# A change to a kernel

A Trainium2 kernel in raw Bass. Each change is traced through the code before it is run; then its result is given, and at the end why.

## The inputs

From the reference program:

~~~python
D_MODEL = 1024
BATCH = 1
SEQ = 2048
DEPTH = 1
DEC_BATCH = 1
DEC_SEQ = 32
PAST_LEN = 512
CHUNK = 64
PAST_CHUNKS = 8
ATT_WINDOW = PAST_CHUNKS * CHUNK
BAND = ATT_WINDOW + CHUNK
MIX_W = D_MODEL
ATT_W = MIX_W // 2
CONV_W = MIX_W - ATT_W
HEAD_DIM = 64
N_HEADS = ATT_W // HEAD_DIM
REL_CLIP = 128
N_REL = 2 * REL_CLIP + 1
CONV_WIDTH = 31
CONV_HIST = CONV_WIDTH - 1
D_FF = -(-8 * D_MODEL // (3 * 256)) * 256
PLE_DIM = 256
IN_COLS = 3 * ATT_W + 2 * CONV_W
EPS = 1e-6
NEG = -1e30
kernel_name = 'hybrid_chunk_attn_conformer_conv_step'
_drawn_inputs = setup_inputs
def setup_inputs(seed: int = 0) -> dict:
    key = jax.random.key(seed)
    ks = jax.random.split(key, 23)
    rows = min(ATT_WINDOW, PAST_LEN)
    def nrm(k, shape, scale):
        return jax.random.normal(k, shape, jnp.float32) * scale
    return {
        'x_prompt': nrm(ks[0], (BATCH, SEQ, D_MODEL), 1.0),
        'x_sample': nrm(ks[1], (DEC_BATCH, DEC_SEQ, D_MODEL), 1.0),
        'p_prompt': nrm(ks[2], (DEPTH, BATCH, SEQ, PLE_DIM), 1.0),
        'p_sample': nrm(ks[3], (DEPTH, DEC_BATCH, DEC_SEQ, PLE_DIM), 1.0),
        'cache_k': nrm(ks[4], (DEPTH, DEC_BATCH, rows, N_HEADS, HEAD_DIM), 1.0),
        'cache_v': nrm(ks[5], (DEPTH, DEC_BATCH, rows, N_HEADS, HEAD_DIM), 0.5),
        'state_conv': nrm(ks[6], (DEPTH, DEC_BATCH, CONV_HIST, CONV_W), 0.5),
        'g_mix': 1.0 + nrm(ks[7], (DEPTH, D_MODEL), 0.02),
        'w_in': nrm(ks[8], (DEPTH, D_MODEL, IN_COLS), D_MODEL ** -0.5),
        'q_gain': 1.0 + nrm(ks[9], (DEPTH, HEAD_DIM), 0.02),
        'k_gain': 1.0 + nrm(ks[10], (DEPTH, HEAD_DIM), 0.02),
        'rel_bias': nrm(ks[11], (DEPTH, N_HEADS, N_REL), 0.1),
        'conv_w': nrm(ks[12], (DEPTH, CONV_WIDTH, CONV_W), CONV_WIDTH ** -0.5),
        'conv_b': nrm(ks[13], (DEPTH, CONV_W), 0.01),
        'conv_ln_g': 1.0 + nrm(ks[14], (DEPTH, CONV_W), 0.02),
        'conv_ln_b': nrm(ks[15], (DEPTH, CONV_W), 0.01),
        'w_out': nrm(ks[16], (DEPTH, MIX_W, D_MODEL), MIX_W ** -0.5),
        'g_ffn': 1.0 + nrm(ks[17], (DEPTH, D_MODEL), 0.02),
        'w_gate_up': nrm(ks[18], (DEPTH, D_MODEL, 2 * D_FF), D_MODEL ** -0.5),
        'w_down': nrm(ks[19], (DEPTH, D_FF, D_MODEL), D_FF ** -0.5),
        'g_ple': 1.0 + nrm(ks[20], (DEPTH, D_MODEL), 0.02),
        'w_ple_gate': nrm(ks[21], (DEPTH, D_MODEL, D_MODEL), D_MODEL ** -0.5),
        'w_ple_proj': nrm(ks[22], (DEPTH, PLE_DIM, D_MODEL), PLE_DIM ** -0.5),
    }
def setup_inputs(seed=0):
    import zlib
    import numpy as np
    out = dict(_drawn_inputs(seed))
    spreads = {}
    factors = {'q_gain': 31.469,
     'rel_bias': 8.0,
     'conv_b': 7.398,
     'conv_ln_g': 6.148,
     'conv_ln_b': 25.997,
     'g_ffn': 4.444,
     'g_ple': 64.0}
    for name, (base, spread) in spreads.items():
        noise = np.random.default_rng([zlib.crc32(name.encode()), seed]).standard_normal(out[name].shape)
        drawn = base * np.exp(spread * noise) if base else spread * noise
        out[name] = __import__('jax').numpy.asarray(drawn.astype(out[name].dtype))
    for name, factor in factors.items():
        out[name] = (out[name] * factor).astype(out[name].dtype)
    return out
~~~

## The kernel

This version passes the check below. Parts that the changes do not touch are left out, as marked.

~~~python
from contextlib import ExitStack
import concourse.bass as bass
from concourse import mybir
F32 = mybir.dt.float32
F32R = mybir.dt.float32r
ACT = mybir.ActivationFunctionType
ALU = mybir.AluOpType
AX = mybir.AxisListType
P = 128
D = 1024
SEQ, DEC = 2048, 32
NT = SEQ + DEC
# ... lines 13 to 15 left out
AW = 512
CT = AW // P
HEADS, HD = 8, 64
CHUNK, PAST = 64, 512
TAPS, HIST = 31, 30
# ... lines 21 to 28 left out
V_GMIX, V_GFFN, V_GPLE, V_GQ, V_GK, V_CB, V_LG, V_LB, V_CW = 0, 8, 16, 24, 25, 26, 30, 34, 38
NVEC = V_CW + CT * TAPS
GPAD = HIST + SEQ + HIST + DEC
CW = 32
NCH = N // CW
# ... lines 34 to 36 left out
        def sb(name, shape, dt=F32, until=None):
            return (until or ctx).enter_context(nc.sbuf_tensor(name, shape, dt))
# ... lines 39 to 60 left out
def gw_load(sp, t, gw, w, ch, arrived):
    rows = t["o_g"].rearrange("(c p) n -> p c n", p=P)
    at = w * N + ch * CW if ch < NCH - 1 else w * N + ((w >> 2) * HIST + ch * CW)
    sp.dma_start(gw[:, :, ch, :], rows[:, :, bass.ds(at, HIST + CW)]).then_inc(arrived, 16)
def constants(nc, t, c, s):
    with ExitStack() as ctx:
        vec_in, raw_in, passed, cleared, filled, shaped, zeroed, high, low = (
# ... lines 68 to 73 left out
        rows = t["o_g"].rearrange("(c p) n -> p c n", p=P)
# ... lines 75 to 124 left out
def passes(nc, out, w, u, kts, first, last):
    mm = None
    for n, (kw, ku) in enumerate(kts):
        for j, (wp, up) in enumerate(((0, 0), (0, 1), (1, 0))):
            mm = nc.tensor.matmul(out, w[wp](kw), u[up](ku), start=first and n == 0 and j == 0,
                                  stop=last and n == len(kts) - 1 and j == 2)
    return mm
class WeightRing:
# ... lines 133 to 143 left out
    def high(self, act, v, pair, slot, kts):
        act.wait_ge(self.loaded[slot], pair * 16 + 16)
        act.wait_ge(self.used, v + 1)
        self.nc.scalar.activation(self.hi[:, slot, 0:kts, :], self.raw[:, slot, 0:kts, :],
                                  ACT.Copy).then_inc(self.hi_done, 1)
# ... lines 149 to 154 left out
def project(nc, t, c, s):
    NU = 20
    QK, VU, GU = 8, 8, 12
    FIN = 10
    with ExitStack() as ctx:
        def sb(name, shape, dt=F32):
            return ctx.enter_context(nc.sbuf_tensor("a_" + name, shape, dt))
        def ps(name, shape):
            return ctx.enter_context(nc.psum_tensor("a_" + name, shape, F32))
        def sem(name):
            return ctx.enter_context(nc.semaphore("a_" + name))
# ... lines 166 to 182 left out
        ps_rs = ps("ps_rs", [P, 512])
        ps_ss = ps("ps_ss", [P, 512])
        ps_bc = ps("ps_bc", [P, 2, 512])
        ps_vt = ps("ps_vt", [P, 2, 512])
        u_read = sem("u_read")
        x_in, x_hi, x_lo, x_sq, x_sum = sem("x_in"), sem("x_hi"), sem("x_lo"), sem("x_sq"), sem("x_sum")
        rs_mm, rs_sd, rs = sem("rs_mm"), sem("rs_sd"), sem("rs")
        z_out, z_sq = sem("z_out"), sem("z_sq")
        ss_mm, ss_sd, ss_r = sem("ss_mm"), sem("ss_sd"), sem("ss_r")
        bc_mm, zn_out, znh_out, znl_out = sem("bc_mm"), sem("zn_out"), sem("znh_out"), sem("znl_out")
        v_tr, v_out, vh_out, vl_out = sem("v_tr"), sem("v_out"), sem("vh_out"), sem("vl_out")
        sig_out, glu_out = sem("sig_out"), sem("glu_out")
        st_qk = [sem("st_q"), sem("st_k")]
        st_v = sem("st_v")
        st_glu = [sem("st_g0"), sem("st_g1")]
# ... lines 198 to 203 left out
        def _(sp):
# ... lines 205 to 210 left out
            sp.sem_inc(st_v, 48)
            for q in range(2):
                sp.sem_inc(st_qk[q], (32, 48)[q])
                sp.sem_inc(st_glu[q], 32)
            with sp.Fori(0, NB) as b:
                for i in range(NU):
# ... lines 217 to 223 left out
                    if FIN <= i < FIN + QK:
                        j = i - FIN
                        m, q = j // 2, j % 2
                        rows = slice(m * P, (m + 1) * P)
                        sp.wait_ge(znl_out, b * QK + (j + 1))
                        sp.dma_start(s["qk"[q] + "h"][rows, bass.ds(b * N, N)], znh[:, q, :].bitcast(F32)).then_inc(st_qk[q], 16)
                        sp.dma_start(s["qk"[q] + "l"][rows, bass.ds(b * N, N)], znl[:, q, :].bitcast(F32)).then_inc(st_qk[q], 16)
                        if q:
                            sp.dma_start(t["o_k"][rows, bass.ds(b * N, N)], zn[:, q, :]).then_inc(st_qk[q], 16)
                    if i == VU + CT:
                        sp.wait_ge(vl_out, b * CT + CT)
                        for dst, src in ((t["o_v"], vt[:, :, :]), (s["vh"], vh[:, :, :].bitcast(F32)),
                                         (s["vl"], vl[:, :, :].bitcast(F32))):
                            sp.dma_start(dst[bass.ds(b * N, N), :].rearrange("(g p) d -> p g d", p=TG),
                                         src).then_inc(st_v, 16)
                    if i > GU and i % 2:
                        m = (i - GU) // 2
                        sp.wait_ge(glu_out, b * CT + (m + 2))
                        rows, cut = slice(m * P, (m + 1) * P), N - DEC
                        sp.dma_start(t["o_g"][rows, bass.ds(b * N + HIST, cut)],
                                     glu[:, m % 2, 0:cut]).then_inc(st_glu[m % 2], 16)
                        sp.dma_start(t["o_g"][rows, bass.ds(b * N + (b >> 2) * HIST + (HIST + cut), DEC)],
                                     glu[:, m % 2, cut:N]).then_inc(st_glu[m % 2], 16)
# ... lines 247 to 253 left out
        def _(act):
# ... lines 255 to 257 left out
            def split_x(k):
                nc.scalar.activation(uh[:, k, :], x[:, k, :], ACT.Identity,
                                     scale=vec[:, V_GMIX + k:V_GMIX + k + 1]).then_inc(x_hi, 1)
            def sqrt_rs(n):
                act.wait_ge(rs_mm, n)
                nc.scalar.activation(sd[:, :], ps_rs[:, 0:N], ACT.Sqrt, scale=1.0 / D,
                                     bias=c["eps"][:, :]).then_inc(rs_sd, 1)
            ring.high(act, 0, 0, 0, KD)
# ... lines 266 to 268 left out
            ring.high(act, 1, 0, 1, KD)
            square_x(16)
            sqrt_rs(1)
            with act.Fori(0, NB) as b:
                for i in range(NU):
# ... lines 274 to 281 left out
                    ring.high(act, b * NU + (i + 2), b * (NU // 2) + (i + 2) // 2, i % 2, KD)
# ... lines 283 to 289 left out
                    if i == QK:
                        act.wait_ge(ss_mm, b * QK + QK)
                        nc.scalar.activation(sd16[:, :], ps_ss[0:16, 0:N], ACT.Sqrt, scale=1.0 / HD,
                                             bias=c["eps"][0:16, :]).then_inc(ss_sd, 1)
                        sqrt_rs(b + 2)
                    if VU < i <= VU + CT:
# ... lines 296 to 298 left out
                        nc.scalar.activation(vh[:, :, m * P:(m + 1) * P],
                                             ps_vt[0:TG, m % 2, :].rearrange("p (g d) -> p g d", g=NG),
                                             ACT.Copy).then_inc(vh_out, 1)
                    if FIN <= i < FIN + QK:
# ... lines 303 to 305 left out
                        nc.scalar.activation(znh[:, q, :], zn[:, q, :], ACT.Copy).then_inc(znh_out, 1)
# ... lines 307 to 318 left out
        def _(dve):
            def sum_x(n):
                dve.wait_ge(x_sq, n)
                nc.vector.tensor_reduce(out=ssum[:, :], in_=xsq[:, :, :].rearrange("p k n -> p n k"),
                                        axis=AX.X, op=ALU.add).then_inc(x_sum, 1)
            def split_x(n, k):
                dve.wait_ge(x_hi, n + (k + 1))
                nc.vector.scalar_tensor_tensor(ul[:, k, :], x[:, k, :], vec[:, V_GMIX + k:V_GMIX + k + 1],
                                               uh[:, k, :].bitcast(F32), ALU.mult, ALU.subtract).then_inc(x_lo, 1)
# ... lines 328 to 330 left out
            dve.sem_inc(z_out, 2)
            dve.sem_inc(glu_out, 1)
            with dve.Fori(0, NB) as b:
                for i in range(NU):
# ... lines 335 to 347 left out
                    dst = zqk[:, i, :] if i < QK else z[:, i % 2, :]
                    nc.vector.tensor_tensor(dst, acc[:, i % 2, 0:N], rstd[:, :], ALU.mult).then_inc(z_out, 1)
# ... lines 350 to 352 left out
                    if VU < i <= VU + CT:
                        m = i - 1 - VU
                        cols = slice(m * P, (m + 1) * P)
# ... lines 356 to 358 left out
                        nc.vector.tensor_tensor(vl[:, :, cols], tr, vh[:, :, cols].bitcast(F32),
                                                ALU.subtract).then_inc(vl_out, 1)
                    if FIN <= i < FIN + QK:
# ... lines 362 to 370 left out
                        nc.vector.tensor_tensor(znl[:, q, :], zn[:, q, :], znh[:, q, :].bitcast(F32),
                                                ALU.subtract).then_inc(znl_out, 1)
# ... lines 373 to 380 left out
        def _(pe):
            pe.sem_inc(ring.used, 2)
# ... lines 383 to 386 left out
            with pe.Fori(0, NB) as b:
                for i in range(NU):
# ... lines 389 to 392 left out
                    if i == 0:
                        for k in range(KD):
                            pe.wait_ge(x_lo, b * KD + (k + 1))
                            mm = passes(nc, acc[:, 0, 0:N], w, u, [(k, k)], k == 0, k == KD - 1)
                    elif i == NU - 1:
                        for k in range(KD):
                            mm = passes(nc, acc[:, i % 2, 0:N], w, u, [(k, k)], k == 0, k == KD - 1)
                            if k < KD - 1:
                                mm.then_inc(u_read, 1)
                    else:
                        mm = passes(nc, acc[:, i % 2, 0:N], w, u, [(k, k) for k in range(KD)], True, True)
                    mm.then_inc(ring.used, 1)
# ... lines 405 to 414 left out
                        if m >= 2:
                            pe.wait_ge(vl_out, b * CT + (m - 1))
                        for g in range(NG):
                            tr = nc.tensor.transpose(ps_vt[0:TG, m % 2, g * P:(g + 1) * P],
                                                     z[:, (i - 1) % 2, g * TG:(g + 1) * TG], c["ident"][:, :])
                        tr.then_inc(v_tr, 1)
                    if FIN <= i < FIN + QK:
                        j = i - FIN
                        pe.wait_ge(ss_r, b + 1)
                        if j >= 2:
                            pe.wait_ge(zn_out, b * QK + (j - 1))
                        nc.tensor.matmul(ps_bc[:, j % 2, 0:N], c["selT"][:, j, :], r16[:, :], start=True,
                                         stop=True).then_inc(bc_mm, 1)
def attend(nc, t, c, s):
    PQ, GT, WIN, PW = P, 6, 6 * P, 5 * P
    UG = 2 * HEADS
    HP = HEADS // 2
    with ExitStack() as ctx:
        def sb(name, shape, dt=F32):
            return ctx.enter_context(nc.sbuf_tensor("b_" + name, shape, dt))
        def ps(name, shape):
            return ctx.enter_context(nc.psum_tensor("b_" + name, shape, F32))
        def sem(name):
            return ctx.enter_context(nc.semaphore("b_" + name))
        bias = sb("bias", [P, HEADS, PW])
# ... lines 440 to 452 stand in the diff
        q_in = [sem(f"q_in{hp}") for hp in range(HP)]
        sc_turn, q_turn = sem("sc_turn"), sem("q_turn")
        qk_done, sc_done, ex_done, rinv_done, pn_done, tr_done = (sem(n) for n in (
# ... lines 456 to 462 stand in the diff
                    "bias0": (first - j) * P}
        FIRST = [{"g": g, "slot": g % 2, "pairs": [pair(j, 4 - 2 * g) for j in range(2)]} for g in range(2)]
        SAMPLE = {"g": 8, "slot": 0,
                  "pairs": [{"q0": 0, "j": 0, "mq": DEC, "tile0": 0, "keys": [P] * 4 + [DEC], "bias0": 0}]}
        def inner(it):
            return [{"g": it * 2 + (2 + k), "slot": k, "pairs": [pair(j, j) for j in range(2)]} for k in range(2)]
        def sections(eng, run):
            run(FIRST, 0, 0, 0)
            with eng.Fori(0, 3) as it:
                run(inner(it), it * (2 * UG) + 2 * UG, it * (2 * HP) + 2 * HP, it * 2 + 2)
            run([SAMPLE], 8 * UG, 8 * HP, 8)
        def units(groups):
# ... lines 475 to 480 stand in the diff
                return [(k, wd, 0, DEC) for k, wd in enumerate(ps_[0]["keys"])]
# ... lines 482 to 494 stand in the diff
            return d.rearrange("(c p) n -> p c n", p=P)
        block = ctx.enter_context(nc.Block())
        @block.sync
        def _(sp):
            def load_window(g):
                sl, at = g["slot"], g["g"]
                short = (2 - at) * 2 * PQ if isinstance(at, int) and at < 2 else 0
                k0 = at * (2 * PQ) - (PAST - short)
                for dst, src in ((kh, "kh"), (kl, "kl")):
                    sp.dma_start(dst[:, sl, :, short:WIN].bitcast(F32),
                                 rows(s[src])[:, :, bass.ds(k0, WIN - short)]).then_inc(win_in[sl], 16)
                for dst, src in ((vh, "vh"), (vl, "vl")):
                    sp.dma_start(dst[:, sl, short // P:GT, :].bitcast(F32),
                                 s[src][bass.ds(k0, WIN - short), :].rearrange("(t p) d -> p t d", p=P)).then_inc(win_in[sl], 16)
            def load_q(n, c0, width):
                for hp in range(HP):
                    if not (isinstance(n, int) and n == 0):
                        sp.wait_ge(qk_done, n * UG + 4 * (hp + 1) - UG)
                        sp.sem_inc(q_turn, 1)
                    for dst, src in ((qh, "qh"), (ql, "ql")):
# ... lines 515 to 523 stand in the diff
            ext = t["ext"]
            sp.dma_start(bias[:, :, :], bass.AP(ext.tensor, P - 1, [[EXT - 1, P], [P * EXT, HEADS], [1, PW]])).then_inc(bias_in, 16)
# ... lines 526 to 532 stand in the diff
                sp.wait_ge(pv_done, n * HP + HP)
            for k in range(2):
                group(k, False)
                load_window({"g": 2 + k, "slot": k})
            with sp.Fori(0, 2) as it:
                for k in range(2):
                    group(it * 2 + (2 + k), False)
                    load_window({"g": it * 2 + (4 + k), "slot": k})
            group(6, False)
            new = bass.ds(SEQ, DEC)
            for dst, name in ((kh, "kh"), (kl, "kl")):
                sp.dma_start(dst[:, 0, :, PAST:PAST + DEC].bitcast(F32), rows(s[name])[:, :, new]).then_inc(win_in[0], 16)
                sp.dma_start(dst[:, 0, :, 0:PAST].bitcast(F32),
                             s["c" + name].rearrange("p (c n) -> p c n", c=HP)).then_inc(win_in[0], 16)
            for dst, name in ((vh, "vh"), (vl, "vl")):
                sp.dma_start(dst[0:DEC, 0, 4, :].bitcast(F32), s[name][new, :]).then_inc(win_in[0], 16)
                sp.dma_start(dst[:, 0, 0:4, :].bitcast(F32),
# ... lines 550 to 556 stand in the diff
            pool.wait_ge(gw_in, 16 * NCH)
            n = 0
            for ct in range(CT):
                yc = y[:, ct, :].rearrange("p (a b) -> p a b", b=CW)
                w0 = V_CW + ct * TAPS
                nc.gpsimd.tensor_scalar(yc, gw[:, ct, :, 0:CW], vec[:, w0:w0 + 1],
                                        vec[:, V_CB + ct:V_CB + ct + 1], ALU.mult, ALU.add).then_inc(cv_step, 1)
            for k in range(1, TAPS):
                for ct in range(CT):
                    yc = y[:, ct, :].rearrange("p (a b) -> p a b", b=CW)
                    tc = tmp[:, :].rearrange("p (a b) -> p a b", b=CW)
                    wk = V_CW + ct * TAPS + k
                    pool.wait_ge(cv_step, CT + 2 * n)
                    nc.gpsimd.tensor_scalar(tc, gw[:, ct, :, k:k + CW], vec[:, wk:wk + 1], 0.0,
                                            ALU.mult, ALU.add).then_inc(cv_step, 1)
                    pool.wait_ge(cv_step, CT + 2 * n + 1)
                    nc.gpsimd.tensor_tensor(yc, yc, tc, ALU.add).then_inc(cv_step, 1)
                    n += 1
        @block.vector
        def _(dve):
            dve.wait_ge(bias_in, 16)
            nc.vector.memset(bias[0:CHUNK, :, PW - CHUNK:PW], NEG).then_inc(masked, 1)
            nc.vector.memset(bias[CHUNK:P, :, 0:CHUNK], NEG).then_inc(masked, 1)
# ... lines 580 to 606 stand in the diff
                                            ALU.mult).then_inc(pn_done, 1)
# ... lines 608 to 614 stand in the diff
                    u = us[last_of[k]]
                    wd = 2 * PQ if u["mq"] == P else DEC
# ... lines 617 to 638 stand in the diff
        def _(act):
# ... lines 640 to 649 stand in the diff
                def high(i):
                    u = us[i]
# ... lines 652 to 680 stand in the diff
        def _(pe):
            def run(groups, n0, k0, g0):
# ... lines 683 to 689 stand in the diff
                        got = 64 * 4 + 16 * 8 if mq != P else u["g"] * 32 + (64 - 32 * sl)
                        pe.wait_ge(win_in[sl], got)
                    if u["hh"] == 0 and u["j"] == 0:
# ... lines 693 to 712 stand in the diff
                    u = us[k * per]
                    todo = products(groups[u["group"]])
                    n = len(todo)
                    if part == 0:
                        pe.wait_ge(ptl_done, n0 + per * (k + 1))
                        if k >= 2:
                            pe.wait_ge(atl_done, k0 + (k - 1))
                    mm = None
                    for x in range(n * part // per, n * (part + 1) // per):
                        a, wd, q0, nq = todo[x]
                        for j, (pt, vt) in enumerate(((pth, vh), (ptl, vh), (pth, vl))):
                            mm = nc.tensor.matmul(ps_o[:, k % 2, :, q0:q0 + nq],
                                                  vt[0:wd, u["slot"], a, u["hp"] * P:(u["hp"] + 1) * P],
                                                  pt[0:wd, k % 2, a, :, q0:q0 + nq],
# ... lines 727 to 738 stand in the diff
                    values(us[-1]["quad"], part)
            sections(pe, run)
def finish(nc, t, c, s):
    OU, HF = 8, KF // 2
    HU = 2 * HF + KD
    GU = [OU, OU + HU]
    DU = [g + 2 * HF for g in GU]
    E0 = OU + 2 * HU
    NU = E0 + KD
    KE = KD + KP
    T0 = KF + KD
    NTAP = CT * TAPS
    with ExitStack() as ctx:
        def sb(name, shape, dt=F32):
            return ctx.enter_context(nc.sbuf_tensor("c_" + name, shape, dt))
        def ps(name, shape):
            return ctx.enter_context(nc.psum_tensor("c_" + name, shape, F32))
        def sem(name):
            return ctx.enter_context(nc.semaphore("c_" + name))
        ring = WeightRing(nc, ctx, "c_", HF)
        h = sb("h", [P, KD, N])
        mh, ml = (sb(n, [P, KD, N], F32R) for n in ("mh", "ml"))
        uh, ul = (sb(n, [P, KD, N], F32R) for n in ("uh", "ul"))
        hh, hl = (sb(n, [P, HF, N], F32R) for n in ("hh", "hl"))
        p = sb("p", [P, KP, N])
# ... lines 764 to 771 left out
        acc, acc_p = ps("acc", [P, 2, 512]), ps("acc_p", [P, 2, 512])
        ps_n, ps_c = ps("ps_n", [P, 512]), ps("ps_c", [P, 512])
        x_in = [sem(f"x_in{m}") for m in range(KD)]
        mix_in, p_in, p_hi, p_lo, gw_in = (sem(n) for n in ("mix_in", "p_in", "p_hi", "p_lo", "gw_in"))
        left = sem("left")
        u_hi, u_lo, sq_out, sum_out = (sem(n) for n in ("u_hi", "u_lo", "sq_out", "sum_out"))
        n_mm, n_sd, n_r = sem("n_mm"), sem("n_sd"), sem("n_r")
        sig_out, gs_out, hid_out, hid_hi, hid_lo = (sem(n) for n in (
            "sig_out", "gs_out", "hid_out", "hid_hi", "hid_lo"))
        e_out, y_out = sem("e_out"), sem("y_out")
        stored = [sem("stored0"), sem("stored1")]
        tap = sem("tap")
        cv_sum, cv_mm, cv_xc, cv_sq, cv_sd, cv_r, cv_xn, cv_aff, cv_out, cv_hi, cv_lo = (sem("cv_" + n) for n in (
            "sum", "mm", "xc", "sq", "sd", "r", "xn", "aff", "out", "hi", "lo"))
# ... lines 786 to 795 left out
        def weights(sp, u):
            kind, half, m = place(u)
            if kind == "out":
                src = t["w_out"][m * P:(m + 1) * P, :]
            elif kind == "gu":
                r = half * 2 * HF + m
                src = t["w_gu"][r * P:(r + 1) * P, :]
            elif kind == "down":
                src = t["w_down"][m * P:(m + 1) * P, half * HF * P:(half + 1) * HF * P]
            else:
                src = t["w_ple"][m * P:(m + 1) * P, :]
            ring.load(sp, src, u % 2, ktiles(u))
        def phases(eng, b, step, fstep, cut=0, peel=0, first=0):
            for u in range(OU):
                step(b, u)
            for half in range(2):
# ... lines 812 to 814 left out
                with eng.Fori(start, HF - cut // 2 - peel) as f:
# ... lines 816 to 818 left out
                for u in range(DU[half] - cut, DU[half] + KD):
# ... lines 820 to 823 left out
        def mix_load(sp, b):
            for dst, src in ((mh, "mh"), (ml, "ml")):
                sp.dma_start(dst[:, 0:CT, :].bitcast(F32),
                             s[src].rearrange("(k p) n -> p k n", p=P)[:, :, bass.ds(b * N, N)]).then_inc(mix_in, 16)
# ... lines 828 to 832 left out
        def _(sp):
# ... lines 834 to 842 left out
            for q in range(2):
                sp.sem_inc(stored[q], 16)
            def step(b, u):
                if u >= E0:
                    m = u - E0
                    sp.wait_ge(y_out, b * KD + (m + 1))
                    sp.dma_start(t["o_y"][bass.ds(b * P, P), m * N:(m + 1) * N], yo[:, m % 2, :]).then_inc(stored[m % 2], 16)
# ... lines 850 to 868 left out
            for q in range(2):
                sp.wait_ge(ring.loaded[q], 16 * (NU * NB // 2 + 2))
                sp.wait_ge(stored[q], 16 * (1 + NB * KD // 2))
# ... lines 872 to 876 left out
        def _(act):
            ring.high(act, 0, 0, 0, KD)
            ring.high(act, 1, 0, 1, KD)
            def tail(n, stage):
# ... lines 881 to 883 left out
                elif stage == "sd":
                    act.wait_ge(cv_mm, n * 2 + 2)
                    nc.scalar.activation(csd[:, :], ps_c[:, 0:N], ACT.Sqrt, scale=1.0 / AW, bias=c["eps"][:, :]).then_inc(cv_sd, 1)
                elif stage == "high":
                    act.wait_ge(cv_out, n + 1)
                    nc.scalar.activation(mh[:, CT:KD, :], cx[:, :, :], ACT.Copy).then_inc(cv_hi, 1)
                else:
                    act.wait_ge(cv_xn, n * CT + (stage + 1))
                    gain, off = (vec[:, v + stage:v + stage + 1] for v in (V_LG, V_LB))
                    nc.scalar.activation(cx[:, stage, :], y[:, stage, :], ACT.Identity, scale=gain, bias=off).then_inc(cv_aff, 1)
                    act.wait_ge(cv_aff, n * (2 * CT) + (2 * stage + 1))
                    nc.scalar.activation(y[:, stage, :], y[:, stage, :], ACT.Sigmoid, scale=gain, bias=off).then_inc(cv_aff, 1)
            def tile_out(b, u, n, m, gain):
                act.wait_ge(left, b * NU + (u + 3))
                nc.scalar.activation(uh[:, m, :], h[:, m, :], ACT.Identity,
                                     scale=vec[:, gain + m:gain + m + 1]).then_inc(u_hi, 1)
# ... lines 900 to 907 left out
            def norm(b, i):
                act.wait_ge(n_mm, b * 2 + (i + 1))
                nc.scalar.activation(sd[:, :], ps_n[:, 0:N], ACT.Sqrt, scale=1.0 / D, bias=c["eps"][:, :]).then_inc(n_sd, 1)
            def step(b, u):
                v = u + 2
                kind, half, m = place(u)
                ring.high(act, b * NU + v, b * (NU // 2) + v // 2, v % 2, ktiles(v % NU))
# ... lines 915 to 923 left out
                if u == 3:
                    act.wait_ge(p_in, b * 16 + 16)
                    nc.scalar.activation(ph[:, :, :], p[:, :, :], ACT.Copy).then_inc(p_hi, 1)
# ... lines 927 to 934 left out
                if u == E0 + 5:
                    tail(b + 1, "high")
            def fstep(b, half, f):
                n, kts = half * HF, ktiles(DU[half]) if isinstance(f, int) else KD
                ring.high(act, b * NU + f * 2 + (GU[half] + 2), b * (NU // 2) + f + (GU[half] // 2 + 1), 0, kts)
                act.wait_ge(left, b * NU + f * 2 + (GU[half] + 3))
                nc.scalar.activation(sig[:, :], g[:, :], ACT.Sigmoid).then_inc(sig_out, 1)
                ring.high(act, b * NU + f * 2 + (GU[half] + 3), b * (NU // 2) + f + (GU[half] // 2 + 1), 1, kts)
                act.wait_ge(hid_out, b * KF + f + (n + 1))
                nc.scalar.activation(hh[:, bass.ds(f, 1), :], hid[:, :].unsqueeze(1), ACT.Copy).then_inc(hid_hi, 1)
            for stage in ("square", "sd", 0, 1, 2, 3, "high"):
# ... lines 946 to 949 left out
        def _(pool):
# ... lines 951 to 954 left out
            def fstep(b, half, f):
                for j in range(2):
                    ring.low(pool, b * NU + f * 2 + (GU[half] + j + 2), j, ktiles(DU[half]) if isinstance(f, int) else KD)
# ... lines 958 to 960 left out
        def _(dve):
            dve.sem_inc(left, 2)
            dve.sem_inc(tap, 1)
            def tail(n, stage):
                if stage == "sum":
                    nc.vector.tensor_reduce(out=csum[:, :], in_=y[:, :, :].rearrange("p c n -> p n c"),
                                            axis=AX.X, op=ALU.add).then_inc(cv_sum, 1)
                elif stage == "center":
                    dve.wait_ge(cv_mm, n * 2 + 1)
                    for ct in range(CT):
                        nc.vector.scalar_tensor_tensor(y[:, ct, :], ps_c[:, 0:N], -1.0 / AW, y[:, ct, :],
                                                       ALU.mult, ALU.add).then_inc(cv_xc, 1)
                elif stage == "sum2":
                    dve.wait_ge(cv_sq, n + 1)
                    nc.vector.tensor_reduce(out=csum[:, :], in_=cx[:, :, :].rearrange("p c n -> p n c"),
                                            axis=AX.X, op=ALU.add).then_inc(cv_sum, 1)
                elif stage == "scale":
# ... lines 978 to 980 left out
                    for ct in range(CT):
                        nc.vector.tensor_tensor(y[:, ct, :], y[:, ct, :], crs[:, :], ALU.mult).then_inc(cv_xn, 1)
# ... lines 983 to 985 left out
                else:
                    dve.wait_ge(cv_hi, n + 1)
                    nc.vector.tensor_tensor(ml[:, CT:KD, :], cx[:, :, :], mh[:, CT:KD, :].bitcast(F32),
                                            ALU.subtract).then_inc(cv_lo, 1)
            def taps(b, k, n):
                for ct in range(CT):
                    yc = y[:, ct, :].rearrange("p (a b) -> p a b", b=CW)
                    dve.wait_ge(tap, b * NTAP + (n * CT + ct - CT + 2))
# ... lines 994 to 1076 left out
        def _(pe):
# ... lines 1078 to 1080 left out
            U = [lambda k: uh[:, k, :], lambda k: ul[:, k, :]]
            M = [lambda k: mh[:, k, :], lambda k: ml[:, k, :]]
            H = [lambda k: hh[:, k, :], lambda k: hl[:, k, :]]
            E = [lambda k: ph[:, k, :], lambda k: pl[:, k, :]]
            ALL = [(k, k) for k in range(KD)]
# ... lines 1086 to 1088 left out
            def first_use(b, i, out, wq):
                pe.wait_ge(u_lo, b * (2 * KD) + (KD * (i + 1) - 2))
                passes(nc, out, wq, U, ALL[:KD - 2], True, False)
                for k in range(KD - 2, KD):
                    pe.wait_ge(u_lo, b * (2 * KD) + (KD * i + k + 1))
                    mm = passes(nc, out, wq, U, [(k, k)], False, k == KD - 1)
# ... lines 1095 to 1098 left out
            def step(b, u):
# ... lines 1100 to 1106 left out
                if u == 0:
                    passes(nc, out, w(q), M, ALL[:CT], True, False)
                    pe.wait_ge(cv_lo, b + 1)
                    mm = passes(nc, out, w(q), M, ALL[CT:], False, True)
                elif kind == "out":
                    mm = passes(nc, out, w(q), M, ALL, True, True)
                elif kind == "down":
                    if m == 0:
# ... lines 1115 to 1117 left out
                        mm = passes(nc, out, w(q), H, [(HF - 1, HF - 1)], False, True)
                    else:
                        mm = passes(nc, out, w(q), H, [(k, k) for k in range(HF)], True, True)
                else:
# ... lines 1122 to 1126 left out
                    mm = first_use(b, 1, out, w(q)) if m == 0 else passes(nc, out, w(q), U, ALL, True, True)
# ... lines 1128 to 1134 left out
            def fstep(b, half, f):
                for j in range(2):
                    pe.wait_ge(ring.lo_done, b * NU + f * 2 + (GU[half] + j + 1))
                    pe.wait_ge(left, b * NU + f * 2 + (GU[half] + j + 1))
                    if isinstance(f, int) and half == j == 0:
                        mm = first_use(b, 0, acc[:, j, 0:N], w(j))
                    else:
                        mm = passes(nc, acc[:, j, 0:N], w(j), U, ALL, True, True)
# ... lines 1143 to 1149 left out
def kernel(x_prompt, x_sample, p_prompt, p_sample, cache_k, cache_v, state_conv, g_mix, w_in, q_gain, k_gain,
# ... lines 1151 to 1168 left out
    part = [wi[AW * i:AW * (i + 1)] for i in range(5)]
# ... lines 1170 to 1198 left out
    for name, shape in outs.items():
# ... lines 1200 to 1209 left out
~~~

## The check

Each version is built for the chip and then run in the instruction-level simulator with its race detector on. The run must end, and the outputs must be finite and agree with the reference within bounds. A version can fail by a data race, a semaphore race, a deadlock, NaN or inf, wrong values, a read of memory that it has not written, or a refusal by the build. The simulator fills memory that was never written with NaN and refuses most reads of bytes that still belong to an earlier tile.

## Change 1, to the kernel above

~~~diff
--- before.py
+++ after.py
@@ -440,13 +440,12 @@
         qh, ql = (sb(n, [P, HP, 2 * PQ], F32R) for n in ("qh", "ql"))
         kh, kl = (sb(n, [P, 2, HP, WIN], F32R) for n in ("kh", "kl"))
         vh, vl = (sb(n, [P, 2, GT, AW], F32R) for n in ("vh", "vl"))
-        pr = sb("pr", [P, 2, PW])
-        nmx, rsum, rinv = sb("nmx", [P, 2]), sb("rsum", [P, 2]), sb("rinv", [P, 2])
+        pr = sb("pr", [P, 3, PW])
+        nmx, rsum, rinv = sb("nmx", [P, 3]), sb("rsum", [P, 3]), sb("rinv", [P, 3])
         pth, ptl = (sb(n, [P, 2, GT, 2, 2 * PQ], F32R) for n in ("pth", "ptl"))
-        ath, atl = (sb(n, [P, HP, 2 * PQ], F32R) for n in ("ath", "atl"))
+        ath, atl = (sb(n, [P, 2, 2 * PQ], F32R) for n in ("ath", "atl"))
         tmp = sb("tmp", [P, N])
-        ps_s = ps("ps_s", [P, 2, 2, 512])
-        ps_t = ps("ps_t", [P, 1024])
+        ps_s, ps_t = ps("ps_s", [P, 3 * 512]), ps("ps_t", [P, 3 * 512])
         ps_o = ps("ps_o", [P, 2, 2, 2 * PQ])
         bias_in, masked, gw_in = sem("bias_in"), sem("masked"), sem("gw_in")
         win_in = [sem("win_in0"), sem("win_in1")]
@@ -456,7 +455,7 @@
             "qk_done", "sc_done", "ex_done", "rinv_done", "pn_done", "tr_done"))
         pth_done, ptl_done, pv_done, ath_done, atl_done = (sem(n) for n in (
             "pth_done", "ptl_done", "pv_done", "ath_done", "atl_done"))
-        stored = sem("stored")
+        stored = [sem("stored0"), sem("stored1")]
         cv_step = sem("cv_step")
         def pair(j, first):
             return {"q0": j * PQ, "j": j, "mq": PQ, "tile0": first, "keys": [P] * (j + 5 - first),
@@ -475,6 +474,9 @@
             return [{**p, "slot": g["slot"], "hp": hp, "hh": hh, "g": g["g"], "group": k, "w": sum(p["keys"]),
                      "quad": k * HP + hp}
                     for k, g in enumerate(groups) for hp in range(HP) for p in g["pairs"] for hh in range(2)]
+        def out_at(us, i):
+            per = 4 if us[0]["mq"] == P else 2
+            return i // per - 1 + 1 if i % per == per - 1 and i // per >= 1 else 0
         def products(g):
             ps_ = g["pairs"]
             if len(ps_) == 1:
@@ -482,13 +484,17 @@
             lo, lo1 = ps_[0]["tile0"], ps_[1]["tile0"]
             whole = [(a, P, 0, 2 * PQ) for a in range(lo1, 5)]
             return whole + [(a, P, 0, PQ) for a in range(lo, lo1)] + [(5, P, PQ, PQ)]
-        def pieces(u):
+        def banks(i, keys):
+            base, cut = (i % 2) * PW, 512 * (i % 2 + 1)
+            return [(base, min(cut, base + keys))] + ([(cut, base + keys)] if base + keys > cut else [])
+        def pieces(i, u):
             mq, full, q0, a = u["mq"], sum(k == P for k in u["keys"]), u["q0"], u["tile0"]
-            flat = ps_t[:, 0:full * P].rearrange("p (t q) -> p t q", q=P)[:, :, 0:mq]
+            base = (i % 2) * PW
+            flat = ps_t[:, base:base + full * P].rearrange("p (t q) -> p t q", q=P)[:, :, 0:mq]
             out = [(flat, lambda tl: tl[:, u["quad"] % 2, a:a + full, u["hh"], q0:q0 + mq])]
             if full < len(u["keys"]):
                 k = u["keys"][-1]
-                out.append((ps_t[0:k, full * P:full * P + mq],
+                out.append((ps_t[0:k, base + full * P:base + full * P + mq],
                             lambda tl: tl[0:k, u["quad"] % 2, a + full, u["hh"], q0:q0 + mq]))
             return out
         def rows(d):
@@ -515,9 +521,10 @@
                         sp.dma_start(dst[:, hp, 0:width].bitcast(F32),
                                      s[src][hp * P:(hp + 1) * P, bass.ds(c0, width)]).then_inc(q_in[hp], 16)
             def store_group(n, c0, width):
-                sp.wait_ge(atl_done, n * HP + HP)
-                for dst, src in ((s["mh"], ath), (s["ml"], atl)):
-                    sp.dma_start(rows(dst)[:, :, c0], src[:, :, 0:width].bitcast(F32)).then_inc(stored, 16)
+                for hp in range(HP):
+                    sp.wait_ge(atl_done, n * HP + (hp + 1))
+                    for dst, src in ((s["mh"], ath), (s["ml"], atl)):
+                        sp.dma_start(dst[hp * P:(hp + 1) * P, c0], src[:, hp % 2, 0:width].bitcast(F32)).then_inc(stored[hp % 2], 16)
             G = 2 * PQ
             load_q(0, 0, G)
             load_window(FIRST[0])
@@ -526,7 +533,8 @@
             for ch in range(NCH):
                 gw_load(sp, t, c["gw"], 0, ch, gw_in)
             load_window(FIRST[1])
-            sp.sem_inc(stored, 32)
+            for q in range(2):
+                sp.sem_inc(stored[q], 32)
             def group(n, last):
                 load_q(n + 1, SEQ if last else (n + 1) * G, DEC if last else G)
                 store_group(n, bass.ds(n * G, G), G)
@@ -550,7 +558,8 @@
                              s["c" + name].rearrange("p (c n) -> p c n", c=HP)).then_inc(win_in[0], 16)
             group(7, True)
             store_group(8, bass.ds(SEQ, DEC), DEC)
-            sp.wait_ge(stored, 32 * 10)
+            for q in range(2):
+                sp.wait_ge(stored[q], 32 * (1 + 9 * HP // 2))
         @block.gpsimd
         def _(pool):
             y, gw, vec = c["y"], c["gw"], c["vec"]
@@ -580,27 +589,24 @@
             def run(groups, n0, k0, g0):
                 us = units(groups)
                 last_of = {u["quad"]: i for i, u in enumerate(us)}
-                quad_done = {i: q for q, i in last_of.items()}
                 def scores(i):
-                    u, half = us[i], us[i]["w"] // 2
-                    mq, h = u["mq"], 2 * u["hp"] + u["hh"]
+                    u = us[i]
+                    mq, h, w, base = u["mq"], 2 * u["hp"] + u["hh"], u["w"], (i % 2) * PW
                     dve.wait_ge(masked, 2)
                     dve.wait_ge(qk_done, n0 + (i + 1))
-                    if i >= 2:
-                        dve.wait_ge(tr_done, n0 + (i - 1))
+                    if i >= 3:
+                        dve.wait_ge(tr_done, n0 + (i - 2))
                     dve.sem_inc(sc_turn, 1)
                     nc.vector.tensor_tensor_reduce(
-                        out=pr[0:mq, i % 2, 0:2 * half].rearrange("p (a b) -> p a b", a=2),
-                        in0=ps_s[0:mq, i % 2, :, 0:half],
-                        in1=bias[0:mq, h, u["bias0"]:u["bias0"] + 2 * half].rearrange("p (a b) -> p a b", a=2),
-                        scale=-1.0, scalar=3e38, op0=ALU.add, op1=ALU.min,
-                        accum_out=nmx[0:mq, i % 2:i % 2 + 1]).then_inc(sc_done, 1)
+                        out=pr[0:mq, i % 3, 0:w], in0=ps_s[0:mq, base:base + w],
+                        in1=bias[0:mq, h, u["bias0"]:u["bias0"] + w], scale=-1.0, scalar=3e38, op0=ALU.add,
+                        op1=ALU.min, accum_out=nmx[0:mq, i % 3:i % 3 + 1]).then_inc(sc_done, 1)
                 def normalise(i):
                     u = us[i]
-                    mq, w, q = u["mq"], u["w"], i % 2
+                    mq, w, q = u["mq"], u["w"], i % 3
                     dve.wait_ge(ex_done, n0 + (i + 1))
-                    if not (isinstance(n0, int) and n0 + i < 2):
-                        dve.wait_ge(pn_done, n0 + (i - 1))
+                    if i >= 3:
+                        dve.wait_ge(pn_done, n0 + (i - 2))
                     nc.vector.reciprocal(rinv[0:mq, q:q + 1], rsum[0:mq, q:q + 1]).then_inc(rinv_done, 1)
                     dve.wait_ge(rinv_done, n0 + (i + 1))
                     nc.vector.tensor_scalar(pr[0:mq, q, 0:w], pr[0:mq, q, 0:w], rinv[0:mq, q:q + 1], None,
@@ -608,7 +614,7 @@
                 def low(i):
                     u = us[i]
                     dve.wait_ge(pth_done, n0 + (i + 1))
-                    for src, dst in pieces(u):
+                    for src, dst in pieces(i, u):
                         last = nc.vector.tensor_tensor(dst(ptl), src, dst(pth).bitcast(F32), ALU.subtract)
                     last.then_inc(ptl_done, 1)
                 def out_low(k):
@@ -617,22 +623,20 @@
                     dve.wait_ge(ath_done, k0 + (k + 1))
                     for hh in range(2):
                         part = slice(HD * hh, HD * hh + HD)
-                        last = nc.vector.tensor_tensor(atl[part, u["hp"], 0:wd], ps_o[part, k % 2, hh, 0:wd],
-                                                       ath[part, u["hp"], 0:wd].bitcast(F32), ALU.subtract)
+                        last = nc.vector.tensor_tensor(atl[part, k % 2, 0:wd], ps_o[part, k % 2, hh, 0:wd],
+                                                       ath[part, k % 2, 0:wd].bitcast(F32), ALU.subtract)
                     last.then_inc(atl_done, 1)
                 scores(0)
                 scores(1)
                 normalise(0)
                 for i in range(len(us)):
+                    if i + 2 < len(us):
+                        scores(i + 2)
                     if i + 1 < len(us):
                         normalise(i + 1)
                     low(i)
-                    if i + 2 < len(us):
-                        scores(i + 2)
-                    if i >= 4 and i - 4 in quad_done and quad_done[i - 4] >= 0 and us[i]["mq"] == P:
-                        out_low(quad_done[i - 4])
-                    if i >= 2 and us[i]["mq"] != P and i - 2 in quad_done:
-                        out_low(quad_done[i - 2])
+                    if out_at(us, i):
+                        out_low(out_at(us, i) - 1)
                 out_low(us[-1]["quad"])
             sections(dve, run)
         @block.scalar
@@ -640,10 +644,9 @@
             def run(groups, n0, k0, g0):
                 us = units(groups)
                 last_of = {u["quad"]: i for i, u in enumerate(us)}
-                quad_done = {i: q for q, i in last_of.items()}
                 def exp(i):
                     u = us[i]
-                    mq, w, q = u["mq"], u["w"], i % 2
+                    mq, w, q = u["mq"], u["w"], i % 3
                     act.wait_ge(sc_done, n0 + (i + 1))
                     nc.scalar.activation(pr[0:mq, q, 0:w], pr[0:mq, q, 0:w], ACT.Exp, scale=-1.0,
                                          bias=nmx[0:mq, q:q + 1], accum_out=rsum[0:mq, q:q + 1]).then_inc(ex_done, 1)
@@ -652,29 +655,26 @@
                     act.wait_ge(tr_done, n0 + (i + 1))
                     if u["quad"] >= 2:
                         act.wait_ge(pv_done, k0 + (u["quad"] - 1))
-                    for src, dst in pieces(u):
+                    for src, dst in pieces(i, u):
                         last = nc.scalar.activation(dst(pth), src, ACT.Copy)
                     last.then_inc(pth_done, 1)
                 def out_high(k):
                     u = us[last_of[k]]
                     wd = 2 * PQ if u["mq"] == P else DEC
                     act.wait_ge(pv_done, k0 + (k + 1))
-                    if u["hp"] == 0:
-                        act.wait_ge(stored, g0 * 32 + 32 * (u["group"] + 1))
+                    act.wait_ge(stored[k % 2], g0 * 64 + 32 * (k // 2 + 1))
                     for hh in range(2):
                         part = slice(HD * hh, HD * hh + HD)
-                        last = nc.scalar.activation(ath[part, u["hp"], 0:wd], ps_o[part, k % 2, hh, 0:wd], ACT.Copy)
+                        last = nc.scalar.activation(ath[part, k % 2, 0:wd], ps_o[part, k % 2, hh, 0:wd], ACT.Copy)
                     last.then_inc(ath_done, 1)
                 exp(0)
                 exp(1)
                 for i in range(len(us)):
-                    high(i)
                     if i + 2 < len(us):
                         exp(i + 2)
-                    if i >= 4 and us[i]["mq"] == P and i - 4 in quad_done:
-                        out_high(quad_done[i - 4])
-                    if i >= 2 and us[i]["mq"] != P and i - 2 in quad_done:
-                        out_high(quad_done[i - 2])
+                    high(i)
+                    if out_at(us, i):
+                        out_high(out_at(us, i) - 1)
                 out_high(us[-1]["quad"])
             sections(act, run)
         @block.tensor
@@ -683,7 +683,7 @@
                 us = units(groups)
                 per = len(us) // (HP * len(groups))
                 def scores(i):
-                    u, half = us[i], us[i]["w"] // 2
+                    u = us[i]
                     part, ct = slice(HD * u["hh"], HD * u["hh"] + HD), u["hp"]
                     mq, sl, q0, at = u["mq"], u["slot"], u["q0"], u["tile0"] * P
                     if i == 0 or us[i - 1]["group"] != u["group"]:
@@ -693,20 +693,25 @@
                         pe.wait_ge(q_in[ct], u["g"] * 32 + 32)
                     if i >= 2:
                         pe.wait_ge(sc_done, n0 + (i - 1))
-                    for a in range(2):
-                        keys = slice(at + a * half, at + (a + 1) * half)
+                    parts = banks(i, u["w"])
+                    for a, z in parts[::-1] if i % 2 else parts:
+                        k0 = at - (i % 2) * PW
+                        if i and 512 <= a < 1024:
+                            pe.wait_ge(qk_done, n0 + i)
                         for j, (qt, kt) in enumerate(((qh, kh), (qh, kl), (ql, kh))):
-                            mm = nc.tensor.matmul(ps_s[0:mq, i % 2, a, 0:half], qt[part, ct, q0:q0 + mq],
-                                                  kt[part, sl, ct, keys], start=j == 0, stop=j == 2)
+                            mm = nc.tensor.matmul(ps_s[0:mq, a:z], qt[part, ct, q0:q0 + mq],
+                                                  kt[part, sl, ct, k0 + a:k0 + z], start=j == 0, stop=j == 2)
                     mm.then_inc(qk_done, 1)
                 def transposes(i):
                     u = us[i]
                     mq = u["mq"]
                     pe.wait_ge(pn_done, n0 + (i + 1))
-                    if i >= 1:
-                        pe.wait_ge(ptl_done, n0 + i)
+                    if i >= 2:
+                        pe.wait_ge(ptl_done, n0 + (i - 1))
+                    base = (i % 2) * PW
                     for k, wd in enumerate(u["keys"]):
-                        mm = nc.tensor.transpose(ps_t[0:wd, k * P:k * P + mq], pr[0:mq, i % 2, k * P:k * P + wd],
+                        mm = nc.tensor.transpose(ps_t[0:wd, base + k * P:base + k * P + mq],
+                                                 pr[0:mq, i % 3, k * P:k * P + wd],
                                                  c["ident"][0:mq, 0:mq])
                     mm.then_inc(tr_done, 1)
                 def values(k, part):
@@ -727,12 +732,12 @@
                                                   start=x == 0 and j == 0, stop=x == n - 1 and j == 2)
                     if part == per - 1:
                         mm.then_inc(pv_done, 1)
-                scores(0)
-                scores(1)
+                for i in range(3):
+                    scores(i)
                 for i in range(len(us)):
                     transposes(i)
-                    if i + 2 < len(us):
-                        scores(i + 2)
+                    if i + 3 < len(us):
+                        scores(i + 3)
                     if i >= per:
                         values(i // per - 1, i % per)
                 for part in range(per):
~~~

### Trace

1. The hunks in order.
- Allocations: `pr`, `nmx`, `rsum`, `rinv` go from 2 slots to 3; `ath`/`atl` shrink to 2 slots; `ps_s` and `ps_t` become flat `[P, 3 * 512]`.
- `stored` becomes two semaphores.
- `out_at` picks the trip for `out_high`/`out_low`.
- `banks` is new; `pieces` takes `i` and offsets `ps_t` by `(i % 2) * PW`.
- `store_group` stores per `hp`; both `stored` get 32 at the start; the final wait changes.
- VectorE: `scores` reads `ps_s[base:base + w]`, waits move to `i - 2`, loop reordered.
- ScalarE: slot `i % 3`, `stored[k % 2]` wait, `exp(i + 2)` before `high(i)`.
- TensorE: scores by bank pieces, three ahead; `transposes` waits `ptl_done` at `n0 + (i - 1)`, no longer `n0 + i`.

2. Space. PSUM: `ps_s` 3 banks, `ps_t` 3, `ps_o` 2×2×256×4 = 4096 bytes = 2 banks; total 8, as before (4+2+2). SBUF: `pr` grows 2560 bytes per partition, `ath` and `atl` shrink 2048 each. It fits.

3. Bank map. PW = 640. Slot 0 covers columns 0..640 (banks 0, 1), slot 1 covers 640..1280 (banks 1, 2). `banks(0, 640)` gives (0,512),(512,640); `banks(1, 640)` gives (640,1024),(1024,1280). Each matmul stays within a bank. Transposes are at most 128 wide at 128-aligned columns, also within a bank. Key index `k0 + a = at - base + a` starts at `at`. The inner `k0` is local to `scores`, which uses no other `k0`. Widths: FIRST group 0 has 128 and 256, group 1 has 384 and 512, inner groups 640, SAMPLE 544. Bank 1 of both tensors is shared by the two slots whenever an odd unit runs, because slot 1 always starts at column 640.

4. `stored` counts. Each quad adds 32 to `stored[hp % 2]`, 64 per group per semaphore, on top of 32. First run, k = 0: wait 32, preset. k = 2: wait 64, after the two DMAs of quad 0. First inner run, g0 = 2, k = 0: 128 + 32 = 160 = 32 + 2×64. The final 32×(1+18) = 608 = 32 + 9×64. A store on the same semaphore cannot be issued before `atl_done` of that quad, which follows the waiting `out_high`, so each wait value is met by complete DMAs only.

5. Deadlock through SP? SP runs `load_q(n + 1)` before `store_group(n)`. For n = 0, the last wait of `load_q(1)` is `qk_done >= 16`, PE `scores(15)`, issued at i = 12. `out_high(2)` stands at ScalarE i = 15 (`out_at`: 15//4 = 3, so k = 2) and needs the store of quad 0. PE reaches i = 12 needing `values(2, 0)` only after `scores(15)`; earlier needs reach `ptl_done` 10 and `sc_done` 14, none behind ScalarE i = 15. SP then passes and stores. For n = 1, `load_q(2)` needs `qk_done >= 32`, `scores(31)` at PE i = 28; `out_high(6)` at ScalarE i = 31 needs the store of quad 4, and `out_high(4)` at i = 23 needs quad 2, stored under `group(0)`. For SAMPLE, `group(7, True)` precedes it and `store_group(8)` waits only on `atl_done`. No cycle is found.

6. `pr` slots. VectorE `scores(i)` waits `tr_done >= n0 + (i - 2)`, so `transposes(i - 3)` has read slot `i % 3`. At a run boundary VectorE has already done `low(last)`, behind `pth_done` and `tr_done` of the last unit. `nmx` and `rsum` reuse follows the same chain. Those are ordered.

7. `ps_t`, same bytes. `transposes(i)` waits `ptl_done >= n0 + (i - 1)`: `low(i - 2)`, the last reader of that slot, is done. No byte overlap is unordered.

8. `ps_t`, same bank. Do the readers of unit i − 1 overlap `transposes(i)` in bank 1? Take the first run, i = 2: unit 2 is j = 1, width 256, slot 0, bank 0 only. Unit 1 sits at columns 640..768 and unit 0 at 0..128; widths up to 512 keep slot 0 in bank 0, so FIRST is clear. In the first inner run (n0 = 32), unit 0 holds columns 0..640. `high(0)` on ScalarE reads 512..640 in bank 1 after `tr_done >= 33`, on all 128 partitions. `transposes(1)` writes 640..1024 in bank 1; it waits `pn_done >= 34` only, since `i >= 2` is false. `pn_done` 34 comes from `normalise(1)`, which VectorE issues before `low(0)` and which follows `exp(1)`; ScalarE issues `exp(1)` before `high(0)`. PE between the two transposes issues `scores(3)`, waiting `sc_done >= 34`, which also precedes `high(0)`. Nothing puts `high(0)` or `low(0)` before `transposes(1)`, and nothing puts them after it. The removed `ptl_done >= n0 + i` wait was that ordering. The Trainium skill, "PSUM — Partial Sum Buffer", states that two engines on one bank and quadrant collide even at disjoint columns, and that the guard has to be by bank, not by address. The same holds in every later trip, for example i = 10: `transposes(10)` writes 512..640 while `low(9)` may read 640..1024.

9. `ps_s`, same bank. PE `scores(i)` waits `sc_done >= n0 + (i - 1)`, VectorE `scores(i - 2)`. The new wait `pe.wait_ge(qk_done, n0 + i)` orders only PE against its own previous unit, which ran on the other row tile. VectorE `scores(i - 1)` is released by that same `qk_done >= n0 + i`. In the first inner run, PE `scores(1)` writes (1024,1280), then (640,1024), while VectorE `scores(0)` reads 0..640 including bank 1, started by `qk_done >= 33`. These two start on the same count and are unordered. This comes before the conflict of step 8.

10. Accumulation bits in bank 1. Each piece's three matmuls are contiguous on PE, with `start` on the first; a later `start` in the bank clears bits only and leaves data. Values would be right if there were no collision.

11. `ps_o` against `out_at`: `values(k, 0)` waits `atl_done >= k0 + (k - 1)`. At PE i = 12 (k = 2) that is `out_low(0)`, VectorE i = 7. `out_high(0)` at ScalarE i = 7 needs `pv_done` 1, from `values(0, 3)` at PE i = 7, which needs nothing later than `ptl_done` 6, `sc_done` 9 and `pn_done` 8. The chain resolves. The last quad but one is covered at i = 31, the last after the loop.

12. Weighing. Space, counts and byte-level orderings close, and no deadlock appears. The shared middle bank of `ps_s` and `ps_t` is written by TensorE while VectorE or ScalarE reads the other slot's columns, with no wait either way, from the first 640-wide unit on. The forecast is a PSUM bank conflict, first at PE `scores(1)` against VectorE `scores(0)` in the first inner run.

Verdict before the run: it fails with a data race (chance of passing: 22 in 100).

### Result

The version failed with a data race.

~~~text
PsumBankConflict: PSUM bank conflict (core 0): DVE READ(b_ps_s) and the earlier PE WRITE(b_ps_s) both use PSUM bank 1, partitions 0-31, and nothing orders them: the earlier instruction is PE instruction #2838 and engine DVE is only synchronized with PE instructions through #2832.
Prior Instruction I-4608 :  PE Matmult out=[dt.float32@b_ps_s_set+640:[[1536, 128], [1, 384]]] in=[dt.float32r@b_kh_set+393216:[[6144, 64], [1, 384]], dt.float32r@b_ql_set+65536:[[1024, 64], [1, 128]]] start_tensor_calc=False stop_tensor_calc=True tile_size=(64, 128) tile_position=(64, 0)  update:S[b_qk_done]++1
Current Instruction I-3055 : DVE TENSOR_TENSOR_REDUCE_ADD_MIN out=[dt.float32@b_pr_set:[[1920, 128], [1, 640]], dt.float32@b_nmx_set:[[3, 128], [1, 1]]] in=[dt.float32@b_ps_s_set:[[1536, 128], [1, 640]], dt.float32@b_bias_set:[[5120, 128], [1, 640]], 300000000000000000000000000000000000000, -1] isa_opcode=174 verify=True op_name=TENSOR_TENSOR_REDUCE_ADD_MIN rd1_en=True subdim=0 shape=CustomDveShape.TTSS imm2=0.0 row=1 perf_max=0 stateful=False 
~~~

## Trying a fix

Step 9 found this: PE #2838 is the last matmul of `scores(1)` at column 640, bank 1; DVE I-3055 reads slot 0's 640 columns, synchronized only through #2832. The `qk_done` wait must become `sc_done`; `ps_t`, step 8, needs `ptl_done` before its bank 1 tiles.

~~~diff
--- before.py
+++ after.py
@@ -698,5 +698,5 @@
                         k0 = at - (i % 2) * PW
                         if i and 512 <= a < 1024:
-                            pe.wait_ge(qk_done, n0 + i)
+                            pe.wait_ge(sc_done, n0 + i)
                         for j, (qt, kt) in enumerate(((qh, kh), (qh, kl), (ql, kh))):
                             mm = nc.tensor.matmul(ps_s[0:mq, a:z], qt[part, ct, q0:q0 + mq],
@@ -709,6 +709,10 @@
                     if i >= 2:
                         pe.wait_ge(ptl_done, n0 + (i - 1))
-                    base = (i % 2) * PW
-                    for k, wd in enumerate(u["keys"]):
+                    base, tiles = (i % 2) * PW, list(enumerate(u["keys"]))
+                    held = i >= 1
+                    for k, wd in tiles[::-1] if i % 2 else tiles:
+                        if held and 512 <= base + k * P < 1024:
+                            pe.wait_ge(ptl_done, n0 + i)
+                            held = False
                         mm = nc.tensor.transpose(ps_t[0:wd, base + k * P:base + k * P + mq],
                                                  pr[0:mq, i % 3, k * P:k * P + wd],
~~~

Bank 1 of `ps_s` is written only after VectorE `scores(i - 1)`, which also orders the two row tiles. Bank 1 of `ps_t` is written only after `low(i - 1)`, hence after `high(i - 1)`. The risk is a new cycle: `scores(i + 3)` on PE needs VectorE `scores(i + 2)`, which needs only `qk_done` and `tr_done` from earlier trips, and `out_low(0)` follows `scores(9)` in trip 7. No cycle shows; a fault in later runs, not yet reached, remains possible. Chance of passing: 83 in 100.

The patched version passed the check.

The pass bears out the `sc_done` wait, which orders the reported pair, and no deadlock arose in the simulator; the chip was not tried. The `ptl_done` wait rests on step 8, since no run reported a conflict on `ps_t`. It cures the fault and keeps the packed slots, but bank 1 writes no longer overlap the neighbour's reads. In `FIRST`, where even units stay in bank 0, the two waits add unneeded order. No run tested the `ps_t` hunk alone. The forecast's "needs only `qk_done` and `tr_done`" is false: `scores(i + 2)` also waits `masked` and queues behind `low(i - 1)`.

## Why change 1 failed

The rule comes from the message and from the Trainium skill, "PSUM — Partial Sum Buffer", which agree: two engines on one bank and quadrant collide even at disjoint columns. Before the change `ps("ps_s", [P, 2, 2, 512])` gave each slot two private banks, so the `sc_done` wait guarded whole banks. The change packs the slots at a stride of 640 columns, so bank 1 holds columns of both, and the `sc_done` wait on unit i − 2 no longer covers the read of unit i − 1 there. If the two overlap on a chip, it raises a collision error and the read mostly returns wrong data (not run).

The trace in hindsight. The forecast of the trace was right. Step 9 decided it and matches the pair in the message.

Step 3 is false in one place; its widths stand. The false words are "shared by the two slots whenever an odd unit runs". Sharing needs an even unit wider than 512, so only widths 640 and 544, as step 8 later used.

Step 8's second fault, on `ps_t`, was never reached by a run that failed; the patched version mends it in the same patch. Step 5's "`ptl_done` 10" is a miscount: `transposes(12)` waits `ptl_done >= 11`, which is `low(10)`. That is still not behind ScalarE i = 15, so its finding stands. The patched version keeps the new loop order and the stores per `hp`, and it passed without a deadlock.

To carry over. When two rotating slots are packed into one flat PSUM tensor at a stride that is not a multiple of 512 fp32 columns, map each slot to banks. Wherever two slots share a bank and a quadrant, check that accesses to them by different engines, reads and writes alike, are ordered, and not only the accesses to the same bytes.
